# A change to a kernel

A Trainium2 kernel in raw Bass. Each change is traced through the code before it is run; then its result is given, and at the end why.

## The inputs

From the reference program:

~~~python
D_MODEL = 1024
BATCH = 1
SEQ = 128
DEPTH = 2
DEC_BATCH = 1
DEC_SEQ = 256
PAST_LEN = 128
GRID_W = 64
D_A = D_MODEL
CONV_A_WIDTH = 3
D_B = D_MODEL
CONV_B_WIDTH = 31
HEAD_DIM = 64
N_Q_HEADS = D_MODEL // HEAD_DIM
N_KV_HEADS = N_Q_HEADS // 4
KV_GROUP = N_Q_HEADS // N_KV_HEADS
D_Q = N_Q_HEADS * HEAD_DIM
D_KV = N_KV_HEADS * HEAD_DIM
Q_BLOCK = 128
ROPE_THETA = 10000.0
N_EXPERTS = 16
N_GROUPS = 4
EXPERTS_PER_GROUP = N_EXPERTS // N_GROUPS
TOPK_GROUPS = 1
TOP_K = 2
D_EXPERT = D_MODEL // 2
MOE_BLOCK = 128
N_BRANCHES = 3
SECTION_WIDTHS = (D_A, D_A, D_A, D_B, D_B, D_Q, D_KV, D_KV, N_BRANCHES * D_MODEL)
SPLIT_POINTS = tuple(int(s) for s in np.cumsum(SECTION_WIDTHS)[:-1])
IN_COLS = sum(SECTION_WIDTHS)
N_MOD = 6
DEEPNORM_ALPHA = (2 * DEPTH) ** 0.25
DEEPNORM_BETA = (8 * DEPTH) ** -0.25
LN_EPS = 1e-5
RMS_EPS = 1e-6
kernel_name = 'hybrid_diffusion_prefix_trunk_step'
~~~

The reference program's inputs, by name, type and shape:

~~~text
x_prompt: float32 [1, 128, 1024]
x_sample: float32 [1, 256, 1024]
c: float32 [1, 1024]
c_ctx: float32 [1024]
cache_k: float32 [1, 2, 128, 4, 64]
cache_v: float32 [1, 2, 128, 4, 64]
w_in: float32 [2, 1024, 9728]
conv_a_w: float32 [2, 3, 1024]
w_a_out: float32 [2, 1024, 1024]
conv_b_w: float32 [2, 31, 1024]
conv_b_b: float32 [2, 1024]
norm_b_g: float32 [2, 1024]
norm_b_b: float32 [2, 1024]
w_b_out: float32 [2, 1024, 1024]
q_norm_g: float32 [2, 64]
k_norm_g: float32 [2, 64]
w_c_out: float32 [2, 1024, 1024]
w_o: float32 [2, 1024, 1024]
w_ada: float32 [2, 1024, 6144]
b_ada: float32 [2, 6144]
ln_g: float32 [2, 2, 1024]
ln_b: float32 [2, 2, 1024]
w_router: float32 [1024, 16]
router_bias: float32 [16]
w_gate_up: float32 [2, 16, 1024, 1024]
w_down: float32 [2, 16, 512, 1024]
~~~

## The kernel

This version passes the check below. Parts that the changes do not touch are left out, as marked.

~~~python
import math
from contextlib import ExitStack
import numpy as np
import concourse.bass as bass
from concourse import mybir
F32 = mybir.dt.float32
F16 = mybir.dt.float16
I32 = mybir.dt.int32
ALU = mybir.AluOpType
ACT = mybir.ActivationFunctionType
AX = mybir.AxisListType
P = 128
BLK = 128
STAGES, SPLITS = 6, 3
PCOL = 256
WSCALE = 64.0
UNSCALE = 1.0 / WSCALE
HEAD = 64
GRID_W = 64
LN_EPS, RMS_EPS = 1e-5, 1e-6
CONVB, CONVA, CONVBB, NBG, NBB, LNG, LNB, BADA, QG, KG, NPAR = 0, 31, 34, 35, 36, 37, 39, 41, 47, 48, 49
def shape_constants():
# ... lines 23 to 31 left out
    half = 16
# ... lines 33 to 39 left out
    earlier = np.triu(np.ones((P, P), np.float32), 1) / 1024
    iota16 = np.tile(np.arange(16, dtype=np.float32), (P, 1))
    table = np.concatenate(
        [ident, mean_of_model, head_mean, rot.T, earlier, np.cos(ang), np.sin(ang), iota16], axis=1)
    return np.ascontiguousarray(table, np.float32), np.tile(np.arange(768), (P, 1)).astype(np.float16)
def section_panels():
    order = [("ada", j) for j in range(8)]
    for j in range(4):
        order += [("bg", j), ("bu", j)]
    order += [("q", j) for j in range(4)] + [("k", 0), ("v", 0)]
    for j in range(4):
        order += [("ac", j), ("ax", j), ("ab", j)]
    order += [("ada", j) for j in (8, 9, 10)]
    ada = iter(range(11, 24))
    for s in "acb":
        for j in range(4):
            order += [("g" + s, j), ("w" + s, j), ("ada", next(ada))]
    order += [("ada", next(ada))]
    order += [("o", j) for j in range(4)]
    return order
MIX = section_panels()
NMIX = len(MIX)
EPANELS = ("gate", "up", "gate", "up", "down", "down")
NEXP = 16
EXPERT_PANELS = NEXP * len(EPANELS)
NPANEL = NMIX + NEXP * len(EPANELS)
COLS = dict(ab=0, ac=1024, ax=2048, bu=3072, bg=4096, q=5120, k=6144, v=6400, ga=6656, gb=7680, gc=8704)
TILES_OF = dict(ada=1, v=3)
ATT0 = MIX.index(("ac", 1))
NBATCH = 12
# ... lines 70 to 73 left out
NTILE = TILE0[-1] + _n
BY_ACT = {"bg", "q", "k", "v", "ac", "ga", "gb", "gc"}
TILE_KIND = [k for k, _j in MIX for _ in range(TILES_OF.get(k, 2))]
NPROJ = 3
GRPS = ((0, slice(0, 128)), (1, slice(128, 384)))
def tiles_freed(upto, act):
    return sum((k in BY_ACT) == act for k in TILE_KIND[:upto])
def act_count(n, i):
    return tiles_freed(TILE0[n] + i + 1, True)
def dve_count(n, i):
    return tiles_freed(TILE0[n] + i + 1, False)
NT_ACT, NT_DVE = tiles_freed(NTILE, True), tiles_freed(NTILE, False)
NSMALL = 27
DVE_STEPS, ACT_STEPS, POOL_STEPS = 314, 8, 186
G_USERS = [MIX.index((k, j)) for k in ("bu", "wa", "wc", "wb") for j in range(4)]
POOL_CHUNKS = 3
_beside = [(MIX.index(("q", 0)) + i, 10) for i in range(6)] + [(MIX.index(("ga", 0)) + i, 7) for i in range(14)]
_taps = [(ch, t) for ch in range(POOL_CHUNKS, 8) for t in range(31)]
CONV_TAPS = {}
# ... lines 93 to 95 left out
LNB_AT = MIX.index(("wc", 1))
def build(nc, x_prompt, x_sample, c, c_ctx, cache_k, cache_v, w_in, conv_a_w, w_a_out, conv_b_w, conv_b_b,
          norm_b_g, norm_b_b, w_b_out, q_norm_g, k_norm_g, w_c_out, w_o, w_ada, b_ada, ln_g, ln_b,
          w_router, router_bias, w_gate_up, w_down, table, iota, y_prompt, y_sample, new_k, new_v):
    DEPTH = w_in.shape[0]
    ALPHA = float((2 * DEPTH) ** 0.25)
    ctx = ExitStack()
    with ctx:
        def sb(name, shape, dt=F32):
            return ctx.enter_context(nc.sbuf_tensor(name, shape, dt))
        def sem(name):
            return ctx.enter_context(nc.semaphore(name))
        stage = sb("stage", [P, STAGES, 2048])
# ... lines 109 to 125 left out
        PS = ctx.enter_context(nc.psum_tensor("PS", [P, 8, 512], F32))
        def region(at, *dims, dt=F32):
            n = math.prod(dims)
            words = n if dt == F32 else n // 2
            v = arena[:, at:at + words]
            if dt != F32:
                v = v.bitcast(dt)
            if len(dims) == 2:
                v = v.rearrange("p (a b) -> p a b", a=dims[0])
            if len(dims) == 3:
                v = v.rearrange("p (a b c) -> p a b c", a=dims[0], b=dims[1])
            return v
        X = region(0, 8, 384)
        H = region(3072, 2, 8, 384, dt=F16)
        BIN = region(6144, 8, 429)
        OPB = region(6144, 2, 8, 384, dt=F16)
        BACC = region(9576, 8, 399)
        OPA = region(12768, 2, 8, 384, dt=F16)
        Q = region(15840, 8, 384)
        SQB = region(15840, 8, 399)
        OPM = region(15840, 2, 8, 384, dt=F16)
        HF = region(19032, 8, 384)
        SQQ = region(19032, 8, 384)
        OPC = region(19032, 2, 8, 384, dt=F16)
        KC = region(22104, 256)
        SQK = region(22360, 2, 384)
        RT = region(23128, 2, 384)
        ROT = region(23896, 2, 256)
        PR = region(22104, 4, 384)
        PT = region(23640, 3, 4, 128)
        M = region(22104, 8, 384)
        KT = region(25176, 2, 512)
        KTS = region(26200, 2, 512)
        V = region(27224, 4, 256)
        AIN = region(28248, 2, 387)
        ACV = region(29024, 2, 385)
        G = region(29800, 2, 384)
        KOUT = region(29800, 256)
        Y = region(30568, 2, 384)
        H2 = region(3072, 8, 384)
        SQ = region(3072, 8, 384)
        GT = region(3072, 2, 512)
        HID = region(4096, 2, 4, 512, dt=F16)
        HTOK = region(6144, 2, 3, 1024, dt=F16)
        XG = region(9216, 2, 8, 896, dt=F16)
        YS = region(9216, 6, 1024)
        YT = region(16384, 8, 896)
        ONE = region(23552, 3, 768, dt=F16)
        GW = region(24704, 3, 768)
        SW = region(27008, 6, 384)
        SIG = region(29800, 2, BLK)
        HF2 = region(29800 + 256, 2, BLK)
        sel_at = [30312]
        def small(*dims):
            n = math.prod(dims)
            sel_at[0] += n
            return region(sel_at[0] - n, *dims)
        LG = region(29800, 384)[0:16]
# ... lines 184 to 192 left out
        PROWS = region(6144, 1024)
        XTOK = region(12768, 3, 1024)
        OUT = region(12768, 3, 1024)
        landed = [sem(f"landed{i}") for i in range(STAGES)]
        hi_done = sem("hi_done")
        lo_done = sem("lo_done")
        panel_used = sem("panel_used")
# ... lines 200 to 231 left out
        sw_full, sw_ok = sem("sw_full"), sem("sw_ok")
        gate_full, up_full, down_full = sem("gate_full"), sem("up_full"), sem("down_full")
        gate_sig, gate_free, up_free, down_free = sem("gate_sig"), sem("gate_free"), sem("up_free"), sem("down_free")
        ys_full, ys_act, ys_dve, f_full = sem("ys_full"), sem("ys_act"), sem("ys_dve"), sem("f_full")
        dve_step, act_step, pool_step = sem("dve_step"), sem("act_step"), sem("pool_step")
        pool_ready, sp_ready = sem("pool_ready"), sem("sp_ready")
        blk_step = sem("blk_step")
        y_full, y_act, y_out = sem("y_full"), sem("y_act"), sem("y_out")
        counts = {}
        def inc(ins, s):
            ins.then_inc(s, 1)
            counts[s.name] = counts.get(s.name, 0) + 1
            return ins
        PER = dict(tile_full=NTILE, tile_act=NT_ACT, tile_dve=NT_DVE, cur_ok=2, h_f=8, h_hi=8, h_lo=8,
# ... lines 246 to 255 left out
        AHEAD = ("tile_dve", "z_ok", "x_ok", "o_full")
        def waiter(eng, layer):
            def wait(s, n):
                eng.wait_ge(s, layer * PER[s.name] + n + (s.name in AHEAD))
            return wait
        def stepper(eng, layer, s):
            k = [0]
            def step(ins):
                inc(ins, s)
                k[0] += 1
                eng.wait_ge(s, layer * PER[s.name] + k[0])
            return step
        def wait_z(wait, k, ch):
            if k == 0:
                wait(tile_dve, dve_count(MIX.index(("o", ch // 2)), ch % 2))
            else:
                wait(z_ok, ch + 1)
        def wait_conv(wait, ch):
            if ch < POOL_CHUNKS:
                wait(conv_b, ch + 1)
            else:
                wait(conv_dve, ch - POOL_CHUNKS + 1)
        def counter(eng, name):
            r = ctx.enter_context(eng.register(name))
            eng.reg_mov(r, 1)
            return r
        def load_slots(eng, ex, what):
            at = bass.ds(ex, 1) if not isinstance(ex, int) else slice(ex, ex + 1)
            return eng.value_load(slots_i[0:1, what, at], min_val=what, max_val=(768, 384)[what])
        def block_at(eng, start, rel):
            at = eng.snap(start + rel)
            return nc.s_assert_within(at, 0, 768, skip_runtime_bounds_check_because="slots end at 768")
        def wait_iota(eng, layer):
            eng.wait_ge(iota_in, layer * 16 + 16)
        block = ctx.enter_context(nc.Block())
        @block.sync
        def _(sp):
            def panel_source(layer, kind, j):
                cols = slice(j * PCOL, (j + 1) * PCOL)
                if kind == "ada":
                    w = w_ada
                elif kind in ("wa", "wb", "wc", "o"):
                    w = dict(wa=w_a_out, wb=w_b_out, wc=w_c_out, o=w_o)[kind]
                else:
                    w = w_in
                    cols = slice(COLS[kind] + j * PCOL, COLS[kind] + (j + 1) * PCOL)
                return w[bass.ds(layer, 1), :, cols].rearrange("l (k p) n -> p (l k) n", p=P)
            with sp.Fori(0, DEPTH) as layer:
                base = layer * NPANEL
                for n, (kind, j) in enumerate(MIX):
                    src = panel_source(layer, kind, j)
                    sp.wait_ge(lo_done, base + n + 1)
                    if (kind, j) == ("ab", 0):
                        sp.sem_inc(sp_ready, 1)
                    sp.dma_start(stage[:, n % STAGES, :].rearrange("p (k n) -> p k n", k=8), src
                                 ).then_inc(landed[n % STAGES], 16)
                with sp.Fori(0, NEXP) as ex:
                    for j, kind in enumerate(EPANELS):
                        if kind == "down":
                            src = w_down[bass.ds(layer, 1), bass.ds(ex, 1), :, (j - 4) * 512:(j - 3) * 512]
                            k = 4
                        else:
                            at = (j // 2) * PCOL + (512 if kind == "up" else 0)
                            src = w_gate_up[bass.ds(layer, 1), bass.ds(ex, 1), :, at:at + PCOL]
                            k = 8
                        sp.wait_ge(lo_done, base + NMIX + 6 * ex + j + 1)
                        sp.dma_start(stage[:, (NMIX + j) % STAGES, :].rearrange("p (k n) -> p k n", k=k),
                                     src.rearrange("l e (k p) n -> p (l e k) n", p=P)
                                     ).then_inc(landed[(NMIX + j) % STAGES], 16)
        @block.gpsimd
        def _(pool):
            with pool.Fori(0, DEPTH) as layer:
                wait = waiter(pool, layer)
                step = stepper(pool, layer, pool_step)
                for ch in range(POOL_CHUNKS):
                    wait(tile_dve, dve_count(MIX.index(("bu", ch // 2)), ch % 2))
                    def tap(out, t):
                        return pool.tensor_tensor(out, BIN[:, ch, t:t + 399],
                                                  cur[:, ch, CONVB + t:CONVB + t + 1].broadcast_to([P, 399]), ALU.mult)
                    step(tap(BACC[:, ch, :], 0))
                    for t in range(1, 31):
                        step(tap(std[:, 0:399], t))
                        step(pool.tensor_tensor(BACC[:, ch, :], BACC[:, ch, :], std[:, 0:399], ALU.add))
                    inc(pool.tensor_tensor(BACC[:, ch, :], BACC[:, ch, :],
                                           cur[:, ch, CONVBB:CONVBB + 1].broadcast_to([P, 399]), ALU.add), conv_b)
                wait_iota(pool, layer)
                wait(slot_ok, 1)
                pool.sem_inc(pool_ready, 1)
                for t in range(3):
                    pool.tensor_scalar(GW[:, t, :], iota768, pick_s[:, 0, t:t + 1], pick_w[:, 0, t:t + 1],
                                       ALU.is_equal, ALU.mult)
                    step(pool.tensor_scalar(gw_tmp[:, t, :], iota768, pick_s[:, 1, t:t + 1], pick_w[:, 1, t:t + 1],
                                            ALU.is_equal, ALU.mult))
                    inc(pool.tensor_tensor(GW[:, t, :], GW[:, t, :], gw_tmp[:, t, :], ALU.add), gw_ok)
        @block.scalar
        def _(act):
# ... lines 352 to 371 left out
            for dst, src in loads:
                act.dma_start(dst, src).then_inc(small_in, 16)
            act.preload_act_table(sigm)
            for s in (gate_sig, down_free, x_ok):
                act.sem_inc(s, 1)
            act.wait_ge(pro_free_dve, 2)
            act.activation(cond[:, 1, :], cond[:, 0, :], sigm).then_inc(cond_sig, 1)
            for ch in range(8):
                act.wait_ge(pro_full, 3 + ch)
                act.activation(X[:, ch, :], PS[:, 4 + (2 + ch) % 4, 0:384], copy).then_inc(pro_free_act, 1)
            n_gate, n_down = counter(act, "act_gate"), counter(act, "act_down")
            with act.Fori(0, DEPTH) as layer:
# ... lines 384 to 386 left out
                def hi(at, ex=0):
                    act.wait_ge(landed[at % STAGES], (layer * (NPANEL // STAGES) + ex + at // STAGES + 1) * 16)
                    if SPLITS <= at < NMIX + SPLITS:
                        old = at - SPLITS
                        wait(tile_full, TILE0[old] + TILES_OF.get(MIX[old][0], 2))
                    if at < SPLITS:
                        act.wait_ge(panel_used, layer * EXPERT_PANELS + at + 1)
                    if at >= NMIX + SPLITS - 1:
                        act.wait_ge(panel_used, layer * EXPERT_PANELS + 6 * ex + at - NMIX + 1)
                    act.activation(split[:, at % SPLITS, 0, :], stage[:, at % STAGES, :], copy,
                                   scale=WSCALE).then_inc(hi_done, 1)
                def layer_norm(k):
                    for ch in range(8):
                        wait_z(wait, k, ch)
                        inc(act.activation(SQ[:, ch, :], X[:, ch, :], square), z_sq)
                    wait(ln_full, 2 * k + 2)
                    inc(act.activation(std[:, 0:384], PS[:, 4, 0:384], square), ln_msq)
                    wait(ln_var, k + 1)
                    inc(act.activation(std[:, 0:384], std[:, 0:384], ACT.Sqrt, bias=eps[:, 0:1]), ln_std)
                    wait(ln_norm, k + 1)
                    for ch in range(8):
                        inc(act.activation(X[:, ch, :], X[:, ch, :], ident_f, scale=cur[:, ch, LNG + k:LNG + k + 1],
                                           bias=cur[:, ch, LNB + k:LNB + k + 1]), x_ok)
# ... lines 410 to 535 left out
                def expert(ex, last=False):
                    cnt, start = load_slots(act, ex, 1), load_slots(act, ex, 0)
                    for j, kind in enumerate(EPANELS):
                        if not (last and j > 3):
                            hi(NMIX + j + 2, ex)
                        if kind == "gate":
                            with act.Fori(0, cnt, BLK):
                                act.wait_ge(gate_free, act.snap(n_gate))
                                act.reg_add(n_gate, n_gate, 1)
                                act.wait_ge(gate_full, act.snap(n_gate))
                                act.activation(SIG, PS[:, j % 3, 0:2 * BLK].rearrange("p (c s) -> p c s", c=2), sigm,
                                               scale=UNSCALE).then_inc(gate_sig, 1)
                        if kind == "down":
                            with act.Fori(0, cnt, BLK) as rel:
                                at = block_at(act, start, rel)
                                act.wait_ge(down_free, act.snap(n_down))
                                act.reg_add(n_down, n_down, 1)
                                act.wait_ge(down_full, act.snap(n_down))
                                c0 = 4 * (j - 4)
                                act.activation(YT[:, c0:c0 + 4, bass.ds(at, BLK)],
                                               PS[:, j % 3, 0:4 * BLK].rearrange("p (c s) -> p c s", c=4), copy,
                                               scale=UNSCALE).then_inc(down_free, 1)
                with act.Fori(0, NEXP - 1) as ex:
                    expert(ex)
                expert(NEXP - 1, last=True)
# ... lines 561 to 564 left out
            for i in range(6):
                act.wait_ge(y_full, i + 1)
                act.activation(OUT[:, i // 2, (i % 2) * 512:(i % 2 + 1) * 512], PS[:, i, :], copy).then_inc(y_act, 1)
            act.wait_ge(y_act, 6)
            act.dma_start(y_prompt[0], OUT[:, 0, :]).then_inc(y_out, 16)
# ... lines 570 to 573 left out
        def _(dve):
# ... lines 575 to 581 left out
            for half in range(2):
                dve.wait_ge(pro_full, half + 1)
                src = PS[:, 4 + half, 0:4 * (DEPTH * NPAR + 2)].rearrange("p (c r) -> p c r", c=4)
                for lay in range(DEPTH):
# ... lines 586 to 597 left out
            with dve.Fori(0, DEPTH) as layer:
# ... lines 599 to 601 left out
                def lo(at, ex=0):
                    dve.wait_ge(hi_done, base + 6 * ex + at + 1)
                    dve.scalar_tensor_tensor(split[:, at % SPLITS, 1, :], stage[:, at % STAGES, :], WSCALE,
                                             split[:, at % SPLITS, 0, :], op0=ALU.mult, op1=ALU.subtract
                                             ).then_inc(lo_done, 1)
                def normalise(x, mean, width):
                    s = std[:, 0:width]
                    step(dve.reciprocal(s, s))
                    step(dve.tensor_tensor(x, x, mean.unsqueeze(1).broadcast_to([P, 8, width]), ALU.subtract))
                    return dve.tensor_tensor(x, x, s.unsqueeze(1).broadcast_to([P, 8, width]), ALU.mult)
                def variance(width):
                    s = std[:, 0:width]
                    step(dve.scalar_tensor_tensor(s, s, -1.0, PS[:, 5, 0:width], op0=ALU.mult, op1=ALU.add))
                    return dve.tensor_scalar(s, s, 0.0, None, ALU.max)
                def layer_norm(k):
                    wait(ln_msq, k + 1)
                    inc(variance(384), ln_var)
                    wait(ln_std, k + 1)
                    inc(normalise(X, PS[:, 4, 0:384], 384), ln_norm)
# ... lines 621 to 798 left out
                def first_of_max(x, out, n):
                    k = key[:, :, 0:n]
                    step(dve.tensor_reduce(top, x, AX.X, ALU.max))
                    step(dve.tensor_tensor(k, x, top.unsqueeze(2).broadcast_to([P, 3, n]), ALU.is_equal))
                    step(dve.scalar_tensor_tensor(k, k, -32.0, iota16[:, 0:n].unsqueeze(1).broadcast_to([P, 3, n]),
                                                  op0=ALU.mult, op1=ALU.add))
                    step(dve.tensor_reduce(top, k, AX.X, ALU.min))
                    step(dve.tensor_tensor(out, k, top.unsqueeze(2).broadcast_to([P, 3, n]), ALU.is_equal))
# ... lines 807 to 865 left out
                def expert(ex, last=False):
                    cnt = load_slots(dve, ex, 1)
                    for j, kind in enumerate(EPANELS):
                        if not (last and j > 3):
                            lo(NMIX + j + 2, ex)
                        if kind == "gate":
                            with dve.Fori(0, cnt, BLK) as rel:
                                dve.reg_add(n_gate, n_gate, 1)
                                done = dve.snap(n_gate)
                                dve.wait_ge(gate_sig, done)
                                dve.scalar_tensor_tensor(GT[:, :, bass.ds(rel, BLK)],
                                                         PS[:, j % 3, 0:2 * BLK].rearrange("p (c s) -> p c s", c=2),
                                                         UNSCALE, SIG, op0=ALU.mult, op1=ALU.mult
                                                         ).then_inc(gate_free, 1)
                        if kind == "up":
                            with dve.Fori(0, cnt, BLK) as rel:
                                silus, before = dve.snap(n_gate), dve.snap(n_up)
                                done = dve.snap(n_up) * 2
                                dve.reg_add(n_up, n_up, 1)
                                now = dve.snap(n_up)
                                dve.wait_ge(gate_free, silus)
                                dve.wait_ge(up_free, before)
                                dve.wait_ge(up_full, now)
                                c0 = j - 1
                                hid = [HID[:, s, c0:c0 + 2, bass.ds(rel, BLK)] for s in range(2)]
                                dve.scalar_tensor_tensor(HF2, PS[:, j % 3, 0:2 * BLK].rearrange("p (c s) -> p c s", c=2),
                                                         UNSCALE, GT[:, :, bass.ds(rel, BLK)], op0=ALU.mult,
                                                         op1=ALU.mult).then_inc(blk_step, 1)
                                dve.wait_ge(blk_step, done + 1)
                                dve.tensor_copy(hid[0], HF2).then_inc(blk_step, 1)
                                dve.wait_ge(blk_step, done + 2)
                                dve.tensor_tensor(hid[1], HF2, hid[0], ALU.subtract).then_inc(up_free, 1)
                with dve.Fori(0, NEXP - 1) as ex:
                    expert(ex)
                expert(NEXP - 1, last=True)
# ... lines 901 to 911 left out
        def _(pe):
# ... lines 913 to 933 left out
            n_gate0, n_down0 = counter(pe, "pe_gate0"), counter(pe, "pe_down0")
            with pe.Fori(0, DEPTH) as layer:
                wait = waiter(pe, layer)
                base = layer * NPANEL
                def products(out, pairs):
                    for x, (lhsT, rhs) in enumerate(pairs):
                        ins = pe.matmul(out, lhsT, rhs, start=(x == 0), stop=(x == len(pairs) - 1))
                    return ins
                def weights(at, k):
                    return [split[:, at % SPLITS, s, :].rearrange("p (k n) -> p k n", k=k) for s in range(2)]
                def three(w, x, chunks, cols):
                    out = []
                    for k in range(chunks):
                        out += [(w[0][:, k, cols], x(0, k)), (w[0][:, k, cols], x(1, k)), (w[1][:, k, cols], x(0, k))]
                    return out
# ... lines 949 to 983 left out
                def row_stats(k, source, squares, ready, sq_ready, full, width):
                    for ch in range(8):
                        ready(ch)
                        ins = pe.matmul(PS[:, 4, 0:width], mean_mat, source[:, ch, :], start=(ch == 0), stop=(ch == 7))
                    inc(ins, full)
                    for ch in range(8):
                        sq_ready(ch)
                        ins = pe.matmul(PS[:, 5, 0:width], mean_mat, squares[:, ch, :], start=(ch == 0), stop=(ch == 7))
                    inc(ins, full)
                def layer_norm(k):
                    row_stats(k, X, SQ, lambda ch: wait_z(wait, k, ch), lambda ch: wait(z_sq, 8 * k + ch + 1),
                              ln_full, 384)
# ... lines 996 to 1095 left out
                for i in range(6):
                    if i == 0:
                        wait(gw_ok, 3)
                    if i >= 4:
                        wait(sw_ok, i - 3)
                    for t in range(3):
                        ins = pe.transpose(PS[:, 4 + i % 4, t * P:(t + 1) * P], GW[:, t, i * P:(i + 1) * P], ident)
                    inc(ins, sw_full)
                def expert(ex):
                    start, cnt = load_slots(pe, ex, 0), load_slots(pe, ex, 1)
                    for j, kind in enumerate(EPANELS):
                        w = weights(NMIX + j, 4 if kind == "down" else 8)
                        if j == 1:
                            pe.reg_mov(n_gate0, n_gate)
                        if j == 4:
                            pe.reg_mov(n_down0, n_down)
                        with pe.Fori(0, cnt, BLK) as rel:
                            gates, ups = pe.snap(n_gate), pe.snap(n_up)
                            downs = pe.snap(n_down if kind != "down" else n_down0)
                            if j == 3:
                                gates = pe.snap(n_gate0)
                            pe.wait_ge(lo_done, STAGES + base + NMIX + 6 * ex + j + 1)
                            if j in (0, 2, 3, 5):
                                pe.wait_ge(gate_free, gates)
                            if j in (0, 1, 3, 4, 5):
                                pe.wait_ge(up_free, ups)
                            if j in (1, 2, 4, 5):
                                pe.wait_ge(down_free, downs)
                            if kind == "down":
                                for cc in range(4):
                                    ins = products(PS[:, j % 3, cc * BLK:(cc + 1) * BLK],
                                                   three(w, lambda s, k: HID[:, s, k, bass.ds(rel, BLK)], 4,
                                                         slice(cc * P, (cc + 1) * P)))
                                pe.reg_add(n_down, n_down, 1)
                                pe.reg_mov(n_down0, n_down)
                                ins.then_inc(down_full, 1)
                            else:
                                at = block_at(pe, start, rel)
                                for cc in range(2):
                                    ins = products(PS[:, j % 3, cc * BLK:(cc + 1) * BLK],
                                                   three(w, lambda s, k: XG[:, s, k, bass.ds(at, BLK)], 8,
                                                         slice(cc * P, (cc + 1) * P)))
                                r, full = (n_gate, gate_full) if kind == "gate" else (n_up, up_full)
                                pe.reg_add(r, r, 1)
                                ins.then_inc(full, 1)
                        pe.matmul(PS[:, 3, 0:4], w[0][:, 0, 0:P], XG[:, 0, 0, 0:4], start=True, stop=True
                                  ).then_inc(panel_used, 1)
                with pe.Fori(0, NEXP - 1) as ex:
                    expert(ex)
                expert(NEXP - 1)
                pe.wait_ge(down_free, pe.snap(n_down))
                wait(sw_ok, 6)
                for i in range(12):
# ... lines 1149 to 1170 left out
_INS = ["x_prompt", "x_sample", "c", "c_ctx", "cache_k", "cache_v", "w_in", "conv_a_w", "w_a_out", "conv_b_w",
        "conv_b_b", "norm_b_g", "norm_b_b", "w_b_out", "q_norm_g", "k_norm_g", "w_c_out", "w_o", "w_ada", "b_ada",
        "ln_g", "ln_b", "w_router", "router_bias", "w_gate_up", "w_down"]
def kernel(**inputs):
# ... lines 1175 to 1179 left out
    for name in _INS + ["table", "iota"]:
        a = np.ascontiguousarray(inputs[name]) if name in inputs else dict(table=table, iota=iota)[name]
        arrays[f"in_{name}"] = a
        args[name] = nc.dram_tensor(f"in_{name}", a.shape, mybir.dt.from_np(a.dtype), kind="ExternalInput").ap()
# ... lines 1184 to 1186 left out
    for name, shape in outs:
        args[name] = nc.dram_tensor(name, shape, F32, kind="ExternalOutput").ap()
# ... lines 1189 to 1192 left out
~~~

## The check

Each version is built for the chip and then run in the instruction-level simulator with its race detector on. The run must end, and the outputs must be finite and agree with the reference within bounds. A version can fail by a data race, a semaphore race, a deadlock, NaN or inf, wrong values, a read of memory that it has not written, or a refusal by the build. The simulator fills memory that was never written with NaN and refuses most reads of bytes that still belong to an earlier tile.

## Change 1, to the kernel above

~~~diff
--- before.py
+++ after.py
@@ -59,10 +59,13 @@
     return order
 MIX = section_panels()
 NMIX = len(MIX)
-EPANELS = ("gate", "up", "gate", "up", "down", "down")
 NEXP = 16
-EXPERT_PANELS = NEXP * len(EPANELS)
-NPANEL = NMIX + NEXP * len(EPANELS)
+EXPERT_FIRST = (("gate", 0), ("up", 0), ("gate", 1), ("up", 1))
+EXPERT_LOOP = (("gate", 0), ("down", 0), ("down", 1), ("up", 0), ("gate", 1), ("up", 1))
+EXPERT_LAST = (("down", 0), ("down", 1))
+EXPERT_PANELS = NEXP * 6
+BANK = {("gate", 0): 0, ("down", 0): 1, ("down", 1): 2, ("up", 0): 4, ("gate", 1): 5, ("up", 1): 6}
+NPANEL = NMIX + EXPERT_PANELS
 COLS = dict(ab=0, ac=1024, ax=2048, bu=3072, bg=4096, q=5120, k=6144, v=6400, ga=6656, gb=7680, gc=8704)
 TILES_OF = dict(ada=1, v=3)
 ATT0 = MIX.index(("ac", 1))
@@ -84,10 +87,10 @@
     return tiles_freed(TILE0[n] + i + 1, False)
 NT_ACT, NT_DVE = tiles_freed(NTILE, True), tiles_freed(NTILE, False)
 NSMALL = 27
-DVE_STEPS, ACT_STEPS, POOL_STEPS = 314, 8, 186
+DVE_STEPS, ACT_STEPS, POOL_STEPS = 254, 8, 308
 G_USERS = [MIX.index((k, j)) for k in ("bu", "wa", "wc", "wb") for j in range(4)]
-POOL_CHUNKS = 3
-_beside = [(MIX.index(("q", 0)) + i, 10) for i in range(6)] + [(MIX.index(("ga", 0)) + i, 7) for i in range(14)]
+POOL_CHUNKS = 5
+_beside = [(MIX.index(("q", 0)) + i, 7) for i in range(6)] + [(MIX.index(("ga", 0)) + i, 4) for i in range(13)]
 _taps = [(ch, t) for ch in range(POOL_CHUNKS, 8) for t in range(31)]
 CONV_TAPS = {}
 for _n, _k in _beside:
@@ -282,6 +285,21 @@
         def load_slots(eng, ex, what):
             at = bass.ds(ex, 1) if not isinstance(ex, int) else slice(ex, ex + 1)
             return eng.value_load(slots_i[0:1, what, at], min_val=what, max_val=(768, 384)[what])
+        def expert_panels(eng, slots, panel):
+            here = slots(0)
+            for i, (kind, half) in enumerate(EXPERT_FIRST):
+                panel(kind, half, NMIX + i, 0, 0, here)
+            with eng.Fori(0, NEXP - 1) as ex:
+                following = eng.snap(ex + 1)
+                here, ahead = slots(ex), slots(following)
+                for i, (kind, half) in enumerate(EXPERT_LOOP):
+                    if kind == "down":
+                        panel(kind, half, NMIX + 4 + i, ex, ex, here)
+                    else:
+                        panel(kind, half, NMIX + 4 + i, ex, following, ahead)
+            here = slots(NEXP - 1)
+            for i, (kind, half) in enumerate(EXPERT_LAST):
+                panel(kind, half, NPANEL - 2 + i, 0, NEXP - 1, here)
         def block_at(eng, start, rel):
             at = eng.snap(start + rel)
             return nc.s_assert_within(at, 0, 768, skip_runtime_bounds_check_because="slots end at 768")
@@ -309,19 +327,20 @@
                         sp.sem_inc(sp_ready, 1)
                     sp.dma_start(stage[:, n % STAGES, :].rearrange("p (k n) -> p k n", k=8), src
                                  ).then_inc(landed[n % STAGES], 16)
-                with sp.Fori(0, NEXP) as ex:
-                    for j, kind in enumerate(EPANELS):
-                        if kind == "down":
-                            src = w_down[bass.ds(layer, 1), bass.ds(ex, 1), :, (j - 4) * 512:(j - 3) * 512]
-                            k = 4
-                        else:
-                            at = (j // 2) * PCOL + (512 if kind == "up" else 0)
-                            src = w_gate_up[bass.ds(layer, 1), bass.ds(ex, 1), :, at:at + PCOL]
-                            k = 8
-                        sp.wait_ge(lo_done, base + NMIX + 6 * ex + j + 1)
-                        sp.dma_start(stage[:, (NMIX + j) % STAGES, :].rearrange("p (k n) -> p k n", k=k),
-                                     src.rearrange("l e (k p) n -> p (l e k) n", p=P)
-                                     ).then_inc(landed[(NMIX + j) % STAGES], 16)
+                def load(kind, half, at, loop, expert, _):
+                    e = bass.ds(expert, 1)
+                    if kind == "down":
+                        src = w_down[bass.ds(layer, 1), e, :, half * 512:(half + 1) * 512]
+                        k = 4
+                    else:
+                        c0 = half * PCOL + (512 if kind == "up" else 0)
+                        src = w_gate_up[bass.ds(layer, 1), e, :, c0:c0 + PCOL]
+                        k = 8
+                    src = src.rearrange("l e (k p) n -> p (l e k) n", p=P)
+                    sp.wait_ge(lo_done, base + 6 * loop + at + 1)
+                    sp.dma_start(stage[:, at % STAGES, :].rearrange("p (k n) -> p k n", k=k), src
+                                 ).then_inc(landed[at % STAGES], 16)
+                expert_panels(sp, lambda expert: None, load)
         @block.gpsimd
         def _(pool):
             with pool.Fori(0, DEPTH) as layer:
@@ -389,9 +408,9 @@
                     if SPLITS <= at < NMIX + SPLITS:
                         old = at - SPLITS
                         wait(tile_full, TILE0[old] + TILES_OF.get(MIX[old][0], 2))
-                    if at < SPLITS:
+                    elif at < SPLITS:
                         act.wait_ge(panel_used, layer * EXPERT_PANELS + at + 1)
-                    if at >= NMIX + SPLITS - 1:
+                    else:
                         act.wait_ge(panel_used, layer * EXPERT_PANELS + 6 * ex + at - NMIX + 1)
                     act.activation(split[:, at % SPLITS, 0, :], stage[:, at % STAGES, :], copy,
                                    scale=WSCALE).then_inc(hi_done, 1)
@@ -533,31 +552,28 @@
                 for i in range(6):
                     wait(sw_full, i + 1)
                     inc(act.activation(SW[:, i, :], PS[:, 4 + i % 4, 0:384], copy), sw_ok)
-                def expert(ex, last=False):
-                    cnt, start = load_slots(act, ex, 1), load_slots(act, ex, 0)
-                    for j, kind in enumerate(EPANELS):
-                        if not (last and j > 3):
-                            hi(NMIX + j + 2, ex)
-                        if kind == "gate":
-                            with act.Fori(0, cnt, BLK):
-                                act.wait_ge(gate_free, act.snap(n_gate))
-                                act.reg_add(n_gate, n_gate, 1)
-                                act.wait_ge(gate_full, act.snap(n_gate))
-                                act.activation(SIG, PS[:, j % 3, 0:2 * BLK].rearrange("p (c s) -> p c s", c=2), sigm,
-                                               scale=UNSCALE).then_inc(gate_sig, 1)
-                        if kind == "down":
-                            with act.Fori(0, cnt, BLK) as rel:
-                                at = block_at(act, start, rel)
-                                act.wait_ge(down_free, act.snap(n_down))
-                                act.reg_add(n_down, n_down, 1)
-                                act.wait_ge(down_full, act.snap(n_down))
-                                c0 = 4 * (j - 4)
-                                act.activation(YT[:, c0:c0 + 4, bass.ds(at, BLK)],
-                                               PS[:, j % 3, 0:4 * BLK].rearrange("p (c s) -> p c s", c=4), copy,
-                                               scale=UNSCALE).then_inc(down_free, 1)
-                with act.Fori(0, NEXP - 1) as ex:
-                    expert(ex)
-                expert(NEXP - 1, last=True)
+                def panel(kind, half, at, loop, expert, slots):
+                    start, cnt = slots
+                    if at < NPANEL - 2:
+                        hi(at + 2, loop)
+                    bank = PS[:, BANK[kind, half], :]
+                    if kind == "gate":
+                        with act.Fori(0, cnt, BLK):
+                            act.wait_ge(gate_free, act.snap(n_gate))
+                            act.reg_add(n_gate, n_gate, 1)
+                            act.wait_ge(gate_full, act.snap(n_gate))
+                            act.activation(SIG, bank[:, 0:2 * BLK].rearrange("p (c s) -> p c s", c=2), sigm,
+                                           scale=UNSCALE).then_inc(gate_sig, 1)
+                    if kind == "down":
+                        with act.Fori(0, cnt, BLK) as rel:
+                            first = block_at(act, start, rel)
+                            act.wait_ge(down_free, act.snap(n_down))
+                            act.reg_add(n_down, n_down, 1)
+                            act.wait_ge(down_full, act.snap(n_down))
+                            act.activation(YT[:, 4 * half:4 * half + 4, bass.ds(first, BLK)],
+                                           bank[:, 0:4 * BLK].rearrange("p (c s) -> p c s", c=4), copy,
+                                           scale=UNSCALE).then_inc(down_free, 1)
+                expert_panels(act, lambda ex: (load_slots(act, ex, 0), load_slots(act, ex, 1)), panel)
                 for i in range(0, 12, 2):
                     wait(ys_full, i + 1)
                     inc(act.activation(YS[:, i // 2, 0:512], PS[:, 4 + i % 4, :], copy), ys_act)
@@ -863,41 +879,34 @@
                     wait(xg_hi, i + 1)
                     inc(dve.tensor_tensor(XG[:, 1, i // 2, at], PS[:, i % 4, 0:384], XG[:, 0, i // 2, at],
                                           ALU.subtract), xg_lo)
-                def expert(ex, last=False):
-                    cnt = load_slots(dve, ex, 1)
-                    for j, kind in enumerate(EPANELS):
-                        if not (last and j > 3):
-                            lo(NMIX + j + 2, ex)
-                        if kind == "gate":
-                            with dve.Fori(0, cnt, BLK) as rel:
-                                dve.reg_add(n_gate, n_gate, 1)
-                                done = dve.snap(n_gate)
-                                dve.wait_ge(gate_sig, done)
-                                dve.scalar_tensor_tensor(GT[:, :, bass.ds(rel, BLK)],
-                                                         PS[:, j % 3, 0:2 * BLK].rearrange("p (c s) -> p c s", c=2),
-                                                         UNSCALE, SIG, op0=ALU.mult, op1=ALU.mult
-                                                         ).then_inc(gate_free, 1)
-                        if kind == "up":
-                            with dve.Fori(0, cnt, BLK) as rel:
-                                silus, before = dve.snap(n_gate), dve.snap(n_up)
-                                done = dve.snap(n_up) * 2
-                                dve.reg_add(n_up, n_up, 1)
-                                now = dve.snap(n_up)
-                                dve.wait_ge(gate_free, silus)
-                                dve.wait_ge(up_free, before)
-                                dve.wait_ge(up_full, now)
-                                c0 = j - 1
-                                hid = [HID[:, s, c0:c0 + 2, bass.ds(rel, BLK)] for s in range(2)]
-                                dve.scalar_tensor_tensor(HF2, PS[:, j % 3, 0:2 * BLK].rearrange("p (c s) -> p c s", c=2),
-                                                         UNSCALE, GT[:, :, bass.ds(rel, BLK)], op0=ALU.mult,
-                                                         op1=ALU.mult).then_inc(blk_step, 1)
-                                dve.wait_ge(blk_step, done + 1)
-                                dve.tensor_copy(hid[0], HF2).then_inc(blk_step, 1)
-                                dve.wait_ge(blk_step, done + 2)
-                                dve.tensor_tensor(hid[1], HF2, hid[0], ALU.subtract).then_inc(up_free, 1)
-                with dve.Fori(0, NEXP - 1) as ex:
-                    expert(ex)
-                expert(NEXP - 1, last=True)
+                def panel(kind, half, at, loop, expert, cnt):
+                    if at < NPANEL - 2:
+                        lo(at + 2, loop)
+                    tile = PS[:, BANK[kind, half], 0:2 * BLK].rearrange("p (c s) -> p c s", c=2)
+                    if kind == "gate":
+                        with dve.Fori(0, cnt, BLK) as rel:
+                            dve.reg_add(n_gate, n_gate, 1)
+                            now = dve.snap(n_gate)
+                            dve.wait_ge(gate_sig, now)
+                            dve.scalar_tensor_tensor(GT[:, :, bass.ds(rel, BLK)], tile, UNSCALE, SIG, op0=ALU.mult,
+                                                     op1=ALU.mult).then_inc(gate_free, 1)
+                    if kind == "up":
+                        with dve.Fori(0, cnt, BLK) as rel:
+                            silus, before = dve.snap(n_gate), dve.snap(n_up)
+                            done = dve.snap(n_up) * 2
+                            dve.reg_add(n_up, n_up, 1)
+                            now = dve.snap(n_up)
+                            dve.wait_ge(gate_free, silus)
+                            dve.wait_ge(up_free, before)
+                            dve.wait_ge(up_full, now)
+                            hid = [HID[:, s, 2 * half:2 * half + 2, bass.ds(rel, BLK)] for s in range(2)]
+                            dve.scalar_tensor_tensor(HF2, tile, UNSCALE, GT[:, :, bass.ds(rel, BLK)], op0=ALU.mult,
+                                                     op1=ALU.mult).then_inc(blk_step, 1)
+                            dve.wait_ge(blk_step, done + 1)
+                            dve.tensor_copy(hid[0], HF2).then_inc(blk_step, 1)
+                            dve.wait_ge(blk_step, done + 2)
+                            dve.tensor_tensor(hid[1], HF2, hid[0], ALU.subtract).then_inc(up_free, 1)
+                expert_panels(dve, lambda ex: load_slots(dve, ex, 1), panel)
                 for i in range(1, 12, 2):
                     wait(ys_full, i + 1)
                     inc(dve.tensor_copy(YS[:, i // 2, 512:1024], PS[:, 4 + i % 4, :]), ys_dve)
@@ -931,7 +940,7 @@
                 ins.then_inc(pro_full, 1)
             pe.wait_ge(cond_ok, 3)
             n_gate, n_up, n_down = (counter(pe, f"pe_{x}") for x in ("gate", "up", "down"))
-            n_gate0, n_down0 = counter(pe, "pe_gate0"), counter(pe, "pe_down0")
+            n_down0 = counter(pe, "pe_down0")
             with pe.Fori(0, DEPTH) as layer:
                 wait = waiter(pe, layer)
                 base = layer * NPANEL
@@ -1101,48 +1110,42 @@
                     for t in range(3):
                         ins = pe.transpose(PS[:, 4 + i % 4, t * P:(t + 1) * P], GW[:, t, i * P:(i + 1) * P], ident)
                     inc(ins, sw_full)
-                def expert(ex):
-                    start, cnt = load_slots(pe, ex, 0), load_slots(pe, ex, 1)
-                    for j, kind in enumerate(EPANELS):
-                        w = weights(NMIX + j, 4 if kind == "down" else 8)
-                        if j == 1:
-                            pe.reg_mov(n_gate0, n_gate)
-                        if j == 4:
-                            pe.reg_mov(n_down0, n_down)
-                        with pe.Fori(0, cnt, BLK) as rel:
-                            gates, ups = pe.snap(n_gate), pe.snap(n_up)
-                            downs = pe.snap(n_down if kind != "down" else n_down0)
-                            if j == 3:
-                                gates = pe.snap(n_gate0)
-                            pe.wait_ge(lo_done, STAGES + base + NMIX + 6 * ex + j + 1)
-                            if j in (0, 2, 3, 5):
-                                pe.wait_ge(gate_free, gates)
-                            if j in (0, 1, 3, 4, 5):
-                                pe.wait_ge(up_free, ups)
-                            if j in (1, 2, 4, 5):
-                                pe.wait_ge(down_free, downs)
-                            if kind == "down":
-                                for cc in range(4):
-                                    ins = products(PS[:, j % 3, cc * BLK:(cc + 1) * BLK],
-                                                   three(w, lambda s, k: HID[:, s, k, bass.ds(rel, BLK)], 4,
-                                                         slice(cc * P, (cc + 1) * P)))
-                                pe.reg_add(n_down, n_down, 1)
+                def panel(kind, half, at, loop, expert, slots):
+                    start, cnt = slots
+                    w = weights(at, 4 if kind == "down" else 8)
+                    bank = PS[:, BANK[kind, half], :]
+                    if (kind, half) == ("down", 0):
+                        pe.reg_mov(n_down0, n_down)
+                    with pe.Fori(0, cnt, BLK) as rel:
+                        gates, ups = pe.snap(n_gate), pe.snap(n_up)
+                        downs = pe.snap(n_down0 if half else n_down)
+                        pe.wait_ge(lo_done, STAGES + base + 6 * loop + at + 1)
+                        if kind == "gate":
+                            pe.wait_ge(gate_free, gates)
+                        if kind in ("up", "down"):
+                            pe.wait_ge(up_free, ups)
+                        if kind == "down":
+                            pe.wait_ge(down_free, downs)
+                            for cc in range(4):
+                                ins = products(bank[:, cc * BLK:(cc + 1) * BLK],
+                                               three(w, lambda s, k: HID[:, s, k, bass.ds(rel, BLK)], 4,
+                                                     slice(cc * P, (cc + 1) * P)))
+                            pe.reg_add(n_down, n_down, 1)
+                            if half:
                                 pe.reg_mov(n_down0, n_down)
-                                ins.then_inc(down_full, 1)
-                            else:
-                                at = block_at(pe, start, rel)
-                                for cc in range(2):
-                                    ins = products(PS[:, j % 3, cc * BLK:(cc + 1) * BLK],
-                                                   three(w, lambda s, k: XG[:, s, k, bass.ds(at, BLK)], 8,
-                                                         slice(cc * P, (cc + 1) * P)))
-                                r, full = (n_gate, gate_full) if kind == "gate" else (n_up, up_full)
-                                pe.reg_add(r, r, 1)
-                                ins.then_inc(full, 1)
-                        pe.matmul(PS[:, 3, 0:4], w[0][:, 0, 0:P], XG[:, 0, 0, 0:4], start=True, stop=True
-                                  ).then_inc(panel_used, 1)
-                with pe.Fori(0, NEXP - 1) as ex:
-                    expert(ex)
-                expert(NEXP - 1)
+                            ins.then_inc(down_full, 1)
+                        else:
+                            first = block_at(pe, start, rel)
+                            for cc in range(2):
+                                ins = products(bank[:, cc * BLK:(cc + 1) * BLK],
+                                               three(w, lambda s, k: XG[:, s, k, bass.ds(first, BLK)], 8,
+                                                     slice(cc * P, (cc + 1) * P)))
+                            r, full = (n_gate, gate_full) if kind == "gate" else (n_up, up_full)
+                            pe.reg_add(r, r, 1)
+                            ins.then_inc(full, 1)
+                    pe.matmul(PS[:, 3, 0:4], w[0][:, 0, 0:P], XG[:, 0, 0, 0:4], start=True, stop=True
+                              ).then_inc(panel_used, 1)
+                expert_panels(pe, lambda ex: (load_slots(pe, ex, 0), load_slots(pe, ex, 1)), panel)
                 pe.wait_ge(down_free, pe.snap(n_down))
                 wait(sw_ok, 6)
                 for i in range(12):
~~~

### Trace

1. The hunks, in order.
 - The panel order becomes `EXPERT_FIRST`, `EXPERT_LOOP` and `EXPERT_LAST`, and `BANK` maps panels to PSUM banks 0, 1, 2, 4, 5, 6 in place of `j % 3`.
 - The step counts become 254/8/308, `POOL_CHUNKS` goes from 3 to 5, and `_beside` changes.
 - `expert_panels` is a new driver for all engines.
 - SP gets `load` (`stage`, `landed`, `lo_done`).
 - ACT's `hi` gets `elif`/`else` (`tile_full`, `panel_used`).
 - ACT's `panel` touches SIG, YT, `gate_sig`, `down_free`.
 - DVE's `panel` touches GT, HF2, HID, `gate_free`, `up_free`, `blk_step`.
 - PE loses `n_gate0`, and its `panel` carries new waits.

2. Panel numbering. MIX has 24 ada + 8 + 4 + 2 + 12 + 24 + 4 = 78 entries, so NMIX = 78, NPANEL = 174 and 174 / 6 = 29. FIRST covers 78..81. Loop trip 0 covers 82..87, and trip 14 covers 84 + 82 = 166..171. LAST covers `NPANEL - 2` = 172, 173. The sequence has no gap, and six panels a trip keep `at % 6` and `at % 3` fixed. SP waits `lo_done >= base + 6*loop + at + 1`, which is one per panel in that sequence.

3. Does `hi` still protect `split`? FIRST calls `hi(80)` to `hi(83)`. `hi(80)` takes the `tile_full` branch with old = 77. `hi(81)` takes `else` and waits for `panel_used >= 81-78+1 = 4`. The wait `at < SPLITS` in layer 0 can only be met with three increments given beforehand, so 4 means that panel 78, the previous user of slot 0, is done. In loop trip 14, i = 5 gives `hi(89, 14)`: 84 + 12 = 96, which means 93 panels used. That frees panel 92's slot, and expert index 95 reuses slot 95 % 3 = 2, which index 92 held. The old third `if` was needed for `hi(80, ex>0)`, which no longer occurs. LAST skips `hi` because 172 < 172 is false. This closes.

4. Tap counts. Pool: 5 × 61 + 3 = 308. DVE taps: 3 × 31 = 93, against 6×7 + 13×4 = 94 places. DVE steps fall by 60, which is two channels of 30. The lines that issue the DVE taps are left out, so that split cannot be confirmed. Pool's `std` scratch, now busy longer, is ordered against other users partly by lines not printed (evacuate and project are out).

5. HID across experts: can up0 of expert 1 overwrite HID while down of expert 0 reads it? PE issues down0(0), down1(0), then up0(1), whose `up_full` comes after those matmuls. The Trainium skill says MATMULs start and complete in program order. DVE writes HID only after `dve.wait_ge(up_full, now)`. Ordered.

6. GT and SIG. gate0(1) rewrites GT on DVE after up1(0) on DVE has read it. PE's down0(0) waits `up_free` at `n_up`, so up1(0) has finished before HID is read. ACT rewrites SIG only after `gate_free` reaches `n_gate`. Both close, GT because DVE itself waits for `blk_step` on the product that read it before it goes on.

7. Banks inside the loop. Gates use 0 and 5 and wait for all earlier `gate_free`; ups use 4 and 6 and wait for all earlier `up_free`. down0 waits for all earlier downs. down1's first block waits `n_down0`, the count before down0, so ACT may still read bank 1 while PE writes bank 2; these are different banks. For its second block `n_down0` equals `n_down`, so the first is evacuated. Dummy matmuls write only bank 3, which no expert reads. Circular waits: ACT does gate0(1) then down0(0), as PE does; DVE follows the same order. No cycle appears.

8. What else holds banks 4, 5, 6 when the experts begin? Directly before them PE runs
 `pe.transpose(PS[:, 4 + i % 4, t * P:(t + 1) * P], ...)` with `inc(ins, sw_full)` for i = 0..5. These fill banks 4, 5, 6, 7, 4, 5. ACT evacuates with `act.activation(SW[:, i, :], PS[:, 4 + i % 4, 0:384], copy)`, incrementing `sw_ok`. PE's own waits are `if i >= 4: wait(sw_ok, i - 3)`, so it waits `sw_ok` 1 and 2 (relative to the layer). The next one is `wait(sw_ok, 6)`, after all the experts.
 When the transposes end, only ACT's reads i = 0 and 1 are known finished. Bank 6 (i = 2), bank 4 (i = 4) and bank 5 (i = 5) may still be pending. The old experts wrote banks 0..3, disjoint from these.

9. Is the first write to bank 4 ordered after ACT's read i = 4? PE runs gate0(0) on bank 0, whose `gate_free` wait is at the pre-existing count. With one block there is no later gate wait; the panel ends with the dummy matmul. Then up0(0) at `at` = 79 waits
 `lo_done >= 6 + base + 80`, meaning panel 79 split, and `up_free >= ups`, the count already reached before any up of this layer. Neither involves `gate_sig` or `sw_ok`.
 Could `lo_done` carry the order? Panel 79's `hi` is issued ahead of the expert code, since the first expert call is `hi(80)`, and the SW loop is the last thing ACT does before that code. So panel 79's split cannot follow SW read 4. The issuing line for panel 79 is not printed, but FIRST contains no `hi(79)`. `load_slots` adds no semaphore wait.
 If expert 0 has more than 128 slots, gate0's second block waits for `gate_free`, hence for `gate_sig`, which ACT raises after the SW loop, and that order would close it. The count depends on routing: 384 tokens with two choices over 16 experts average 48, so one block is the expected case.

10. The other two banks. gate1(0) on bank 5 waits `gate_free` at the count after gate0(0). That needs DVE's multiply, which needs ACT's sigmoid, placed after all six SW copies in ACT's strict FIFO. So bank 5 is ordered, and up1 on bank 6 comes later still on PE. Only bank 4 stays exposed.

11. End of the experts. `pe.wait_ge(down_free, ...)` and `wait(sw_ok, 6)` precede the YT transposes into banks 4..7. Ups were freed before the downs, and gates were freed before the ups that use them. Nothing new is exposed there.

12. Weighing. The new order, counters and slot arithmetic hold. The fault is up0 of expert 0 writing bank 4 while ACT's SW copy i = 4 reads it, with no semaphore path between them. The Trainium skill calls TensorE writing a bank while ScalarE reads the same bank and quadrant an unarbitrated collision. A race detector should report it even when timing separates the accesses, before any wrong value is compared. The expectation is a data race on PSUM, with the unprinted `std` ordering as a lesser doubt.

Verdict before the run: it fails with a data race (chance of passing: 15 in 100).

### Result

The version failed with a data race.

~~~text
PsumBankConflict: PSUM bank conflict (core 0): PE WRITE(PS) and the earlier Activation READ(PS) both use PSUM bank 4, partitions 0-31, and nothing orders them: the earlier instruction is Activation instruction #405 and engine PE is only synchronized with Activation instructions through #402.
Prior Instruction I-3619 : ACT Activation wait:S[sw_full]>=R[Activation_tmp_3536] out=[dt.float32@arena_set+28544:[[31336, 128], [1, 384]]] in=[dt.float32@PS_set+2048:[[4096, 128], [1, 384]], 0, 1, 0] func=ActivationFunctionType.Copy  update:S[sw_ok]++1
Current Instruction I-12738 :  PE Matmult out=[dt.float32@PS_set+2048:[[4096, 128], [1, 128]]] in=[dt.float16@arena_set:R[PE_tmp_12736][[62672, 128], [1, 128]], dt.float16@split_set+4096:[[12288, 128], [1, 128]]] start_tensor_calc=True stop_tensor_calc=False tile_size=(128, 128) tile_position=(0, 0) 
~~~

## Trying a fix

Steps 8 and 9 found it. PE Matmult I-12738 is up0 writing bank 4; Activation #405 (I-3619) is SW copy i = 4. PE knows Activation only through #402, copy i = 1, from `wait(sw_ok, i - 3)` reaching 2. Move `wait(sw_ok, 6)` ahead of PE's expert panels.

~~~diff
--- before.py
+++ after.py
@@ -1146,7 +1146,7 @@
                     pe.matmul(PS[:, 3, 0:4], w[0][:, 0, 0:P], XG[:, 0, 0, 0:4], start=True, stop=True
                               ).then_inc(panel_used, 1)
+                wait(sw_ok, 6)
                 expert_panels(pe, lambda ex: (load_slots(pe, ex, 0), load_slots(pe, ex, 1)), panel)
                 pe.wait_ge(down_free, pe.snap(n_down))
-                wait(sw_ok, 6)
                 for i in range(12):
                     if i >= 4:
~~~

All six SW copies finish before any expert matmul, so banks 4, 5 and 6 are free whatever the slot counts. PE has issued its six `sw_full` increments by then, and ACT's copies need no expert result, so no cycle arises. The later products still follow the wait in PE's order. No count changes. What remains is a second fault hidden in the new expert order, or in layer 1 around Pool's longer use of `std`, whose neighbours are not printed. Chance of passing: 86 in 100.

The patched version passed the check.

The patched version passed, which bears out the missing order; it was not run on a chip. The patch cures the fault with a real wait. It gives up some overlap: gate0(0) writes bank 0 and did not need the SW copies finished. `wait(sw_ok, 5)` just before the first up0 would be narrower, but was not tried. The bank layout and panel order stay. That #402 is copy i = 1 is inferred from the spacing.

## Why change 1 failed

Two engines on one PSUM bank and quadrant need an order between them. The rule comes from the message and the Trainium skill's PSUM page. Before the change the experts kept to banks 0 to 3, so the late `wait(sw_ok, 6)` sufficed. That page reports no hardware arbitration, an error and wrong data, so a run on the chip would go wrong whenever the two overlap. It would also go wrong if up0 wrote bank 4 before copy i = 4 read it, since the copy would then take up0's products. It was not run there.

The trace in hindsight. The forecast before the first run rested on the real cause; steps 8 and 9 decided it, and both hold.

One slip, outside the argument: step 1 calls `expert_panels` a driver for all engines, but Pool does not call it.

Step 9's claim about panel 79 and its single block rested on an unprinted `hi` call and an average of 48 slots. The message settles that no order reached PE. Step 3's three early `panel_used` increments were inferred as well.

Step 4's doubt about `std` and the DVE tap split stays unread in the code. The patched version leaves the Pool chunks alone, and the simulator reported nothing there. Step 10's finding that bank 4 alone is exposed was not tested separately, since the patch puts the wait before every expert bank.

To carry over. When a change moves matmul outputs to other PSUM banks, list what the preceding phase leaves unread in those banks, and check that each of those reads is ordered before the first new write there, by a direct wait or through a chain of waits as in step 10.
